# A change to a kernel

A Trainium2 kernel in raw Bass. Each change is traced through the code before it is run; then its result is given, and at the end why.

## The inputs

From the reference program:

~~~python
D_MODEL = 1024
BATCH = 1
SEQ = 256
DEPTH = 2
N_A_LAYERS = DEPTH // 2
N_B_LAYERS = DEPTH - N_A_LAYERS
N_DENSE = (DEPTH + 1) // 2
N_MOE = DEPTH // 2
HGRN_HEADS = 8
HGRN_HEAD_DIM = D_MODEL // HGRN_HEADS
HGRN_CHUNK = 64
NSA_HEADS = 16
NSA_KV_HEADS = 4
NSA_HPG = NSA_HEADS // NSA_KV_HEADS
NSA_HEAD_DIM = D_MODEL // NSA_HEADS
N_BRANCH = 3
CMP_BLOCK = 32
CMP_STRIDE = 16
CMP_HIDDEN = 256
SLC_BLOCK = 64
SLC_TOP = 16
WINDOW = 512
Q_BLOCK = 128
REL_BUCKETS = 32
REL_MAX_DIST = 2048
FFN_DIM = 2816
N_EXPERTS = 8
TOP_K = 2
EXPERT_DIM = 3584
NORM_EPS = 1e-6
NEG_INF = -1e30
FORCE_BONUS = 1e4
kernel_name = "hybrid_hgrn2_nsa_yoco_moe"
_drawn_inputs = setup_inputs
def setup_inputs(seed: int = 0) -> dict:
    key = jax.random.key(seed)
    ks = jax.random.split(key, 32)
    f32 = jnp.float32
    H, dh, G = NSA_HEADS, NSA_HEAD_DIM, NSA_KV_HEADS
    def nrm(k, shape, fan_in):
        return jax.random.normal(k, shape, f32) * fan_in ** -0.5
    def gain(k, shape):
        return 1.0 + 0.02 * jax.random.normal(k, shape, f32)
    return {
        'x': jax.random.normal(ks[0], (BATCH, SEQ, D_MODEL), f32),
        'norm_mix_g': gain(ks[1], (DEPTH, D_MODEL)),
        'norm_ffn_g': gain(ks[2], (DEPTH, D_MODEL)),
        'a_w_in': nrm(ks[3], (N_A_LAYERS, D_MODEL, 4 * D_MODEL), D_MODEL),
        'a_w_out': nrm(ks[4], (N_A_LAYERS, D_MODEL, D_MODEL), D_MODEL),
        'a_onorm_g': gain(ks[5], (N_A_LAYERS, HGRN_HEAD_DIM)),
        'lb_param': 0.1 * jax.random.normal(ks[6], (DEPTH, D_MODEL), f32),
        'kv_norm_g': gain(ks[7], (D_MODEL,)),
        'w_kv': nrm(ks[8], (D_MODEL, N_BRANCH * 2 * G * dh), D_MODEL),
        'k_norm_g': gain(ks[9], (N_BRANCH, dh)),
        'cmp_pos_k': 0.02 * jax.random.normal(ks[10], (CMP_BLOCK, dh), f32),
        'cmp_w1_k': nrm(ks[11], (CMP_BLOCK * dh, CMP_HIDDEN), CMP_BLOCK * dh),
        'cmp_w2_k': nrm(ks[12], (CMP_HIDDEN, dh), CMP_HIDDEN),
        'cmp_pos_v': 0.02 * jax.random.normal(ks[13], (CMP_BLOCK, dh), f32),
        'cmp_w1_v': nrm(ks[14], (CMP_BLOCK * dh, CMP_HIDDEN), CMP_BLOCK * dh),
        'cmp_w2_v': nrm(ks[15], (CMP_HIDDEN, dh), CMP_HIDDEN),
        'b_w_in': nrm(ks[16], (N_B_LAYERS, D_MODEL, H * dh + N_BRANCH * H), D_MODEL),
        'b_w_out': nrm(ks[17], (N_B_LAYERS, H * dh, D_MODEL), H * dh),
        'b_qnorm_g': gain(ks[18], (N_B_LAYERS, dh)),
        'rel_bias': 0.2 * jax.random.normal(ks[19], (REL_BUCKETS, H), f32),
        'ffn_w_gu': nrm(ks[20], (N_DENSE, D_MODEL, 2 * FFN_DIM), D_MODEL),
        'ffn_w_down': nrm(ks[21], (N_DENSE, FFN_DIM, D_MODEL), FFN_DIM),
        'moe_router': nrm(ks[22], (N_MOE, D_MODEL, N_EXPERTS), D_MODEL),
        'moe_w_gu': nrm(ks[23], (N_MOE, N_EXPERTS, D_MODEL, 2 * EXPERT_DIM), D_MODEL),
        'moe_w_down': nrm(ks[24], (N_MOE, N_EXPERTS, EXPERT_DIM, D_MODEL), EXPERT_DIM),
    }
def setup_inputs(seed=0):
    import zlib
    import numpy as np
    out = dict(_drawn_inputs(seed))
    spreads = {}
    factors = {'kv_norm_g': 5.87,
     'k_norm_g': 4.062,
     'cmp_pos_k': 22.76,
     'cmp_pos_v': 35.645,
     'b_qnorm_g': 3.703}
    for name, (base, spread) in spreads.items():
        noise = np.random.default_rng([zlib.crc32(name.encode()), seed]).standard_normal(out[name].shape)
        drawn = base * np.exp(spread * noise) if base else spread * noise
        out[name] = __import__('jax').numpy.asarray(drawn.astype(out[name].dtype))
    for name, factor in factors.items():
        out[name] = (out[name] * factor).astype(out[name].dtype)
    return out
~~~

## The kernel

This version passes the check below. Parts that the changes do not touch are left out, as marked.

~~~python
import math
from contextlib import ExitStack
import numpy as np
import concourse.bass as bass
from concourse import mybir
F32 = mybir.dt.float32
F32R = mybir.dt.float32r
I32 = mybir.dt.int32
U32 = mybir.dt.uint32
ALU = mybir.AluOpType
ACT = mybir.ActivationFunctionType
AX = mybir.AxisListType
P = 128
D = 1024
KC = D // P
T = 256
TT = T // P
BANKS = 8
RING, SLOT = 6, 2048
PAIRS = 3
HEADS_A = 8
CH = 32
NCH = T // CH
PER_TILE = NCH // TT
MID = CH // 2 - 1
FFN = 2816
# ... lines 27 to 29 left out
CMP, STRIDE, HID = 32, 16, 256
# ... lines 31 to 35 left out
E, ED = 8, 3584
EK = ED // P
TILE = 96
TURNS = -(-T // TILE)
ITEMS = 16
assert E + 2 * T // TILE < ITEMS and TURNS == 3
GROUPS = TILE // 32
WIDE = 1792
# ... lines 44 to 46 left out
PIECE = D // 4
# ... lines 48 to 52 left out
ITEM = tile_chunks("gate", 0) + tile_chunks("up", 0) + tile_chunks("gate", 1) + tile_chunks("dn", 0, range(KC // 2))
# ... lines 54 to 67 left out
def constants():
# ... lines 69 to 76 left out
    c["slots"] = np.tile(np.arange(TILE)[None, :], (P, 1))
# ... lines 78 to 84 left out
def layout(c):
    at, out = 0, {}
# ... lines 87 to 97 left out
ROW_O, ROW_Q, ROW_K, ROW_POS = 7 * KC, 7 * KC + 1, 7 * KC + 2, 7 * KC + 5
# ... lines 99 to 105 left out
    def job(name, bank=None, among=range(BANKS)):
# ... lines 107 to 124 left out
        for tt in range(TT):
# ... lines 126 to 131 left out
    for tt in range(TT):
# ... lines 133 to 163 left out
    for tt in ORDER:
# ... lines 165 to 193 left out
def stream_table():
# ... lines 195 to 204 left out
    raw, pair, slots, pairs = {}, {}, [0] * RING, [0] * PAIRS
# ... lines 206 to 213 left out
def trunk(nc, ins, out):
    J, JBASE, JTURN, JPER = job_table()
    HALVES, RAW, RAW_BASE, PAIR, PAIR_BASE = stream_table()
    CPOS, CWIDTH = layout(constants())
    ctx = ExitStack()
    with ctx:
        def sb(name, shape, dt=F32):
            return ctx.enter_context(nc.sbuf_tensor(name, shape, dt))
        def sem(name):
            return ctx.enter_context(nc.semaphore(name))
# ... lines 224 to 235 left out
        hT = sb("hT", [P, KC, T])
        xn = sb("xn", [P, KC, T])
# ... lines 238 to 252 left out
        ps = ctx.enter_context(nc.psum_tensor("ps", [P, BANKS, 512], F32))
# ... lines 254 to 256 left out
        def K(name):
            at, n = CPOS[name]
            return const[:, at:at + n]
        def area(at, *shape, parts=P):
            n = int(np.prod(shape))
            assert at + n <= AR, (at, n)
            v = arena[0:parts, at:at + n]
            if len(shape) == 1:
                return v
            letters = "abcd"[:len(shape)]
            return v.rearrange(f"p ({' '.join(letters)}) -> p {' '.join(letters)}",
                               **{x: s for x, s in zip(letters[1:], shape[1:])})
# ... lines 269 to 288 left out
        def state(g, a):
            if STATE_AT[g, a] is None:
                return xn[:, 2 * g - 2:2 * g, :].rearrange("p a t -> p (a t)").rearrange("p (h e) -> p h e", e=P)
# ... lines 292 to 297 left out
        OT = xn
# ... lines 299 to 312 left out
        GB = xn[:, KC - 1, :]
# ... lines 314 to 325 left out
        acc = area(2048, TT, D)
        x_rows, item_x = area(0, TT, D), area(8000, GROUPS, PIECE)
        squares = area(4096, 4, 512)
        tok_ssq, tok_rstd, tok_part = area(11122, 2, TT), area(11126, TT), area(11128, TT)
        XT = area(8768, GROUPS, KC, 32)
        SU = area(4096, GROUPS, QUARTER)
# ... lines 332 to 337 stand in the diff
        first_row, second_row = area(7472, E), area(7480, E)
        spare = area(7500, 1)
        row_f = area(7488, TT, 2)
        row_at = area(7492, TT, 2).bitcast(U32)
        third_row, row_turn = area(7512, E), area(7520, TT, E)
        row_gap, row_later = area(7504, TT, 1), area(7506, TT, 1)
# ... lines 344 to 348 left out
        tw = area(10116, TT, 3)
        oh = area(10122, TT, 2, E)
        mask, pos = area(10154, TT, E), area(10186, TT, E)
        cnt = area(10202, E)
# ... lines 353 to 358 left out
        bank_free = [sem(f"bank_free{b}") for b in range(BANKS)]
# ... lines 360 to 373 left out
        act_step, dve_step, pool_step = sem("act_step"), sem("dve_step"), sem("pool_step")
# ... lines 375 to 385 left out
        gelu_ready, sq_b, rs_b, norm_b, gates_ready = [sem(n) for n in ("gelu_ready", "sq_b", "rs_b", "norm_b", "gates_ready")]
        pc_shift, pc_exp, pc_ready = sem("pc_shift"), sem("pc_exp"), sem("pc_ready")
        row_max, exp_done, weight_ready, p_ready, pv_done = [sem(n) for n in ("row_max", "exp_done", "weight_ready", "p_ready", "pv_done")]
        top_diff, top_exp, top_sig, mask_ready = sem("top_diff"), sem("top_exp"), sem("top_sig"), sem("mask_ready")
        router_scaled, tok_squared, tok_rstd_ready = sem("router_scaled"), sem("tok_squared"), sem("tok_rstd_ready")
# ... lines 391 to 396 stand in the diff
        stored = sem("stored")
        def free_bank(eng, job):
            b, k = J[job]
            if k:
                eng.wait_ge(bank_free[b], k)
# ... lines 402 to 423 left out
        def make_hi(eng, name):
# ... lines 425 to 428 left out
            eng.activation(w_hi[:, m, :], src, ACT.Copy).then_inc(hi_ready[m], 1)
        def make_lo(eng, name):
            m, k = PAIR[name]
            eng.wait_ge(hi_ready[m], k + 1)
            eng.tensor_tensor(w_lo[:, m, :], ring[:, RAW[name][0], :], w_hi[:, m, :].bitcast(F32), ALU.subtract).then_inc(lo_ready[m], 1)
        def columns(part):
            return slice(part * 2048 // PARTS, (part + 1) * 2048 // PARTS)
# ... lines 436 to 484 left out
        def bank_count(name, i):
            b, k = JTURN[name]
            return b, JBASE[b] + k + i * JPER[b]
# ... lines 488 to 496 left out
        def _(sp):
# ... lines 498 to 512 left out
            def small_loads():
                def row_load(at, src):
                    sp.dma_start(rows[at:at + src.shape[0], 0:src.shape[1]], src).then_inc(rows_loaded, 16)
# ... lines 516 to 520 left out
                for half in range(2):
                    for at, src in ((ROW_Q, ins["b_qnorm_g"]), (ROW_K, ins["k_norm_g"])):
                        n = src.shape[0]
                        sp.dma_start(rows[at:at + n, DH * half:DH * half + DH], src).then_inc(rows_loaded, 16)
# ... lines 525 to 533 left out
            for n, name in enumerate(HALVES):
# ... lines 535 to 547 left out
                elif kind in ("ga", "up"):
                    at = (FFN if kind == "up" else 0) + 256 * c
                    sp.dma_start(by_cols, columns(gu, at, 256)).then_inc(slot_ready[s], 16)
                elif kind == "dn":
                    sp.dma_start(by_rows, down[256 * c:256 * c + 256, :].rearrange("(k p) n -> p k n", p=P)).then_inc(slot_ready[s], 16)
                elif kind in ("kv0", "k", "v"):
                    at = 512 * c + (256 if kind == "v" else 0) if kind != "kv0" else 256 * c
                    sp.dma_start(by_cols, columns(kv, at, 256)).then_inc(slot_ready[s], 16)
# ... lines 556 to 563 left out
            for n in range(E + 2 * T // TILE):
                sp.dma_start(item_rows.ap()[n], hT[0:TILE, 0:KC // 2, :].rearrange("p c t -> p (c t)")).then_inc(rows_set, 16)
            e_gu, e_down = ins["moe_w_gu"][0], ins["moe_w_down"][0]
            def load_item(i, e, slot_free):
                w_gu = e_gu[bass.ds(e, 1)].rearrange("o (p k) n -> p (o k) n", p=P)
                w_dn = e_down[bass.ds(e, 1)].rearrange("o (j p r) d -> p (o j) (r d)", j=TILES, p=P)
                for m, (kind, j, q) in enumerate(ITEM):
# ... lines 571 to 574 left out
                    else:
                        at = (ED if kind == "up" else 0) + WIDE * j
                        sp.dma_start(v, w_gu[:, q, at:at + WIDE]).then_inc(ready, 16)
# ... lines 578 to 592 left out
            n_items = sp.value_load(route[0:1, ITEMS:ITEMS + 1], min_val=E, max_val=ITEMS - 1)
# ... lines 594 to 597 left out
            for tt in range(TT):
                sp.wait_ge(combined, tt + 1)
                sp.dma_start(out[0, P * tt:P * tt + P, :], acc[:, tt, :]).then_inc(stored, 16)
            sp.wait_ge(stored, 16 * TT)
        @block.gpsimd
        def _(pool):
# ... lines 604 to 607 left out
            for b in range(4):
# ... lines 609 to 611 left out
                pool.tensor_scalar(v, v, -1.0, 1.0, ALU.mult, ALU.add).then_inc(k_ready, 1)
# ... lines 613 to 619 left out
            def add_squares(s):
                pool.wait_ge(squared, 4 * s)
                pool.tensor_tensor(xn[:, 0:4, :], xn[:, 0:4, :], xn[:, 4:8, :], ALU.add).then_inc(pool_added, 1)
                pool.wait_ge(pool_added, s)
                pool.tensor_tensor(xn[:, 0:2, :], xn[:, 0:2, :], xn[:, 2:4, :], ALU.add).then_inc(squares_added, 1)
# ... lines 625 to 630 left out
            pool.tensor_tensor(w_router[:, :, :], w_router[:, :, :], moe_gain.unsqueeze(2).to_broadcast([P, KC, E]), ALU.mult).then_inc(router_scaled, 1)
            pool.wait_ge(router_scaled, 1)
            mix_gain = cols[:, ROW_MIX + KC:ROW_MIX + 2 * KC]
            pool.tensor_tensor(w_gate[:, :, :], w_gate[:, :, :], mix_gain.unsqueeze(2).to_broadcast([P, KC, 3 * HB]), ALU.mult).then_inc(gate_folded, 1)
# ... lines 635 to 637 left out
            pool.dma_start(scratch.ap().rearrange("p h x -> h p x"),
                           biasrow[:, 0:row].unsqueeze(1).to_broadcast([HB, COPIES, row])).then_inc(rows_out, 16)
# ... lines 640 to 668 left out
            steps = [0]
            def link(ins_):
                steps[0] += 1
                ins_.then_inc(pool_step, 1)
                pool.wait_ge(pool_step, steps[0])
# ... lines 674 to 676 left out
            for tt in range(TT):
                pool.tensor_scalar(x_rows[:, tt, :], acc[:, tt, :], tok_rstd[:, tt:tt + 1], None, ALU.mult).then_inc(x_rows_ready, 1)
# ... lines 679 to 715 left out
            link(pool.tensor_tensor(earlier, earlier, row_gap, ALU.subtract))
            link(pool.tensor_tensor(later, later, row_gap, ALU.add))
            pool.tensor_copy(row_at, row_f).then_inc(row_index, 1)
            everything = item_rows.ap().rearrange("i p d -> (i p) d")
            pool.wait_ge(x_rows_ready, TT)
            pool.wait_ge(rows_set, 16 * (E + 2 * T // TILE))
            pool.wait_ge(row_index, 1)
# ... lines 723 to 727 left out
            link(pool.tensor_tensor(tw_gap, tw[:, :, 2:3], tw[:, :, 1:2], ALU.subtract))
            link(pool.tensor_tensor(tw_gap, tw_gap, row_later, ALU.mult))
            link(pool.tensor_tensor(tw[:, :, 1:2], tw[:, :, 1:2], tw_gap, ALU.add))
            pool.tensor_tensor(tw[:, :, 2:3], tw[:, :, 2:3], tw_gap, ALU.subtract).then_inc(row_index, 1)
            pool.memset(spare, 0.0).then_inc(rows_free, 1)
            pool.wait_ge(rows_free, 1)
            n_before_last = pool.value_load(route[0:1, ITEMS + 1:ITEMS + 2], min_val=E - 1, max_val=E + 2 * T // TILE - 1)
            pool.wait_ge(x_scattered, 16 * 2 * TT)
            def load_rows(i, src):
                pool.wait_ge(x_ready, i + 1)
                for n in range(4):
                    pool.dma_start(item_x[32 * n:32 * n + 32, :, :],
                                   src[:, :, PIECE * n:PIECE * n + PIECE].rearrange("o (a t) d -> t (o a) d", t=32)).then_inc(item_x_in, 16)
            def keep_rows(i):
                for n in range(2):
                    b, k = bank_count(("y", n), i)
                    pool.wait_ge(bank_free[b], k + 1)
                rows_i = item_rows.ap()[bass.ds(i, 1)]
                for n in range(4):
                    pool.dma_start(rows_i[:, :, PIECE * n:PIECE * n + PIECE].rearrange("o (a t) d -> t (o a) d", t=32),
                                   yt[32 * n:32 * n + 32, :, :]).then_inc(rows_kept, 16)
                pool.wait_ge(rows_kept, i * 64 + 64)
                pool.tensor_tensor(spare, spare, spare, ALU.add).then_inc(rows_free, 1)
            def rows_again(a):
                for tt in range(TT):
                    pool.indirect_dma_start(picked_rows[tt][a], None, everything,
                                            bass.IndirectOffsetOnAxis(row_at[:, tt, a:a + 1], 0)).then_inc(rows_back[2 * tt + a], 16)
            with pool.Fori(0, n_before_last) as i:
                load_rows(i, item_rows.ap()[bass.ds(i + 1, 1)])
                keep_rows(i)
# ... lines 758 to 764 stand in the diff
            tt, j = units[8 * n][0], n % 2
            act.activation(OT[:, 4 * j:4 * j + 4, P * tt:P * tt + P], ps[:, k, :].rearrange("p (c t) -> p c t", c=4),
                           ACT.Copy).then_inc(bank_free[k], 1)
        @block.scalar
        def _(act):
            steps = [0]
            def link(ins_):
                steps[0] += 1
                ins_.then_inc(act_step, 1)
                act.wait_ge(act_step, steps[0])
# ... lines 775 to 778 left out
            def scaled_hi(sources, gain):
                filled(act, (sources, 3))
                for b in range(4):
                    evacuated(act, (sources, b))
                    for c in (2 * b, 2 * b + 1):
                        last = act.activation(x_hi[:, T * c:T * c + T], hT[:, c, :], ACT.Copy, scale=cols[:, gain + c:gain + c + 1])
                    last.then_inc(x_hi_ready, 1)
            def square_all():
                for b in range(4):
                    act.activation(xn[:, 2 * b:2 * b + 2, :], hT[:, 2 * b:2 * b + 2, :], ACT.Square).then_inc(squared, 1)
# ... lines 789 to 797 left out
            def x_hi_of(v):
                act.activation(x_hi[:, v[0]], v[1], ACT.Copy).then_inc(x_hi_ready, 1)
# ... lines 800 to 825 left out
            for b in range(4):
                k = filled(act, ("i", b))
                act.activation(VA[:, :, 256 * b:256 * b + 256], ps[:, k, :].rearrange("p (a n) -> p a n", a=TT), ACT.Copy).then_inc(bank_free[k], 1)
# ... lines 829 to 842 left out
            def keys_out(a):
                act.wait_ge(ke_ready, 2 * a + 2)
                for tt in range(TT):
                    k = filled(act, ("KH", tt, a))
                    act.activation(KH[:, a, tt, :, :], ps[:, k, :].rearrange("p (h d) -> p h d", h=4), ACT.Copy).then_inc(bank_free[k], 1)
            def first_state(a):
                k = filled(act, ("U", 0, a, 0))
                act.activation(state(1, a), ps[:, k, :].rearrange("p (h e) -> p h e", e=P), ACT.Copy).then_inc(bank_free[k], 1)
# ... lines 851 to 891 left out
            for j in range(FFN // 256):
# ... lines 893 to 904 left out
                act.activation(hid[:, j % 2, 0, :], HF[:, j % 2, :], ACT.Copy).then_inc(hid_hi, 1)
# ... lines 906 to 961 left out
            act.activation(GH[:, :, :], turned_hid[:, :, 0:G * NCMP], ACT.Copy).then_inc(gelu_done, 1)
# ... lines 963 to 970 left out
            act.activation(KCT, ps[:, k, 0:G * NCMP], ACT.Copy).then_inc(bank_free[k], 1)
            for s in range(len(units) + LAG):
# ... lines 973 to 989 left out
                if 1 <= s <= len(units) and not both_on_pool(s - 1):
# ... lines 991 to 993 left out
                    act.activation(v, v, ACT.Copy, scale=RW[:, u, 0:1]).then_inc(p_ready, 1)
                if s >= LAG:
                    u = s - LAG
                    if units[u][0]:
# ... lines 998 to 1000 left out
                        act.activation(PTB[:, u % 4, :], ps[:, k, :], ACT.Copy).then_inc(bank_free[k], 1)
                    elif u % 2 == 1:
                        k = filled(act, ("PT", u - 1))
                        pv_release(act, u - 4)
                        act.activation(PTB[:, u % 4 - 1:u % 4 + 1, 0:T], ps[:, k, :].rearrange("p (u n) -> p u n", u=2), ACT.Copy).then_inc(bank_free[k], 1)
                    if u % 8 == 7 and u > 8:
                        heads_out(act, u // 8 - 1)
            for half in range(2):
                if half:
                    heads_out(act, 3)
                for b in (2 * half, 2 * half + 1):
                    for n in (half, half + 2):
                        evacuated(act, ("OT", n))
                    x_hi_of((slice(512 * b, 512 * b + 512), OT[:, 2 * b:2 * b + 2, :].rearrange("p c t -> p (c t)")))
# ... lines 1015 to 1018 left out
            def tokens_copied(n):
                act.activation(acc[:, n // 2, 512 * (n % 2):512 * (n % 2) + 512], ps[:, HTOK[n], :], ACT.Copy).then_inc(bank_free[HTOK[n]], 1)
# ... lines 1021 to 1029 left out
            steps[0] += TT
            act.wait_ge(act_step, steps[0])
# ... lines 1032 to 1034 left out
            act.activation(tw[:, :, 0:1], tw[:, :, 0:1], ACT.Exp, scale=-1.0).then_inc(top_exp, 1)
            act.wait_ge(small_loaded, 16 * 8)
            for n in range(2):
                filled(act, ("gather", n))
                for m in range(4):
                    c = 4 * n + m
                    last = act.activation(XT[:, :, c, :], ps[:, 6 + n, TILE * m:TILE * m + TILE].rearrange("p (a t) -> p a t", a=GROUPS),
                                          ACT.Copy, scale=x_gain[:, c:c + 1])
                last.then_inc(bank_free[6 + n], 1)
            act.activation(x_mark, eps[:, :], ACT.Copy).then_inc(x_ready, 1)
# ... lines 1045 to 1051 stand in the diff
                    for a in range(GROUPS):
# ... lines 1053 to 1058 stand in the diff
                    if n == 0:
# ... lines 1060 to 1065 stand in the diff
            def link(ins_):
                steps[0] += 1
                ins_.then_inc(dve_step, 1)
                dve.wait_ge(dve_step, steps[0])
            dve.memset(eps[:, :], EPS).then_inc(eps_set, 1)
            def residual_in(tt):
                for n in range(2):
                    k = filled(dve, ("xT", 2 * tt + n))
                    dve.tensor_copy(hT[:, 4 * n:4 * n + 4, P * tt:P * tt + P],
# ... lines 1075 to 1082 left out
            for c in range(KC):
                dve.wait_ge(x_hi_ready, c // 2 + 1)
                last = dve.scalar_tensor_tensor(x_lo[:, T * c:T * c + T], ps[:, 4 + c // 2, T * (c % 2):T * (c % 2) + T],
                                                cols[:, ROW_MIX + c:ROW_MIX + c + 1], x_hi[:, T * c:T * c + T].bitcast(F32),
                                                ALU.mult, ALU.subtract)
                if c % 2 == 1:
                    last.then_inc(x_lo_ready, 1)
            def x_lo_of(v):
                x_pieces[0] += 1
                dve.wait_ge(x_hi_ready, x_pieces[0])
                dve.tensor_tensor(x_lo[:, v[0]], v[1], x_hi[:, v[0]].bitcast(F32), ALU.subtract).then_inc(x_lo_ready, 1)
            x_pieces = [4]
            def input_lo(x):
                for b in range(4):
                    x_lo_of((slice(512 * b, 512 * b + 512), x[:, 2 * b:2 * b + 2, :].rearrange("p c t -> p (c t)")))
            def scaled_lo(gain):
                for b in range(4):
                    x_pieces[0] += 1
                    dve.wait_ge(x_hi_ready, x_pieces[0])
                    for c in (2 * b, 2 * b + 1):
                        last = dve.scalar_tensor_tensor(x_lo[:, T * c:T * c + T], hT[:, c, :], cols[:, gain + c:gain + c + 1],
                                                        x_hi[:, T * c:T * c + T].bitcast(F32), ALU.mult, ALU.subtract)
                    last.then_inc(x_lo_ready, 1)
            per_token = rstd[:, :].unsqueeze(1).to_broadcast([P, 2, T])
# ... lines 1107 to 1116 left out
            for h in range(HEADS_A):
                evacuated(dve, ("f", h // 2))
                dve.tensor_scalar(FG[:, h, :], FG[:, h, :], lbs[:, 2, h:h + 1], lbs[:, 1, h:h + 1], ALU.mult, ALU.add).then_inc(fgate_ready, 1)
# ... lines 1120 to 1125 left out
            for b in range(4):
                dve.wait_ge(logf_ready, b + 1)
                for h in (2 * b, 2 * b + 1):
                    dve.tensor_tensor_scan(BC[:, h, :], K("restart"), QM[:, h, :], 0.0, ALU.mult, ALU.add).then_inc(cum_ready, 1)
                dve.wait_ge(cum_ready, 2 * b + 2)
                v = slice(per * b, per * b + per)
                dve.tensor_sub(qm3[:, v, :], mids[:, v, :], mids[:, v, MID:MID + 1].to_broadcast([P, per, CH])).then_inc(mid_ready, 1)
                dve.tensor_sub(ke3[:, v, :], mids[:, v, CH - 1:CH].to_broadcast([P, per, CH]), mids[:, v, :]).then_inc(end_ready, 1)
# ... lines 1134 to 1142 left out
            def states(tt, a):
                dve.wait_ge(dec_ready, a + 1)
                for c in range(PER_TILE):
# ... lines 1146 to 1150 left out
                    for n in range(4):
                        at = (4 * a + n) * NCH + g
# ... lines 1153 to 1155 left out
            def gated_heads(b):
                a = b // 2
                evacuated(dve, ("g", b))
                for tt in range(TT):
                    k = filled(dve, ("O", tt, a))
                    for h in (2 * b, 2 * b + 1):
                        at = HEADS_A * tt + h
# ... lines 1163 to 1168 left out
            def heads_lo(b):
                x_pieces[0] += 1
                dve.wait_ge(x_hi_ready, x_pieces[0])
                dve.scalar_tensor_tensor(o_lo[:, 512 * b:512 * b + 512], ps[:, 6 + b % 2, :], cols[:, ROW_O:ROW_O + 1],
                                         o_hi[:, 512 * b:512 * b + 512].bitcast(F32), ALU.mult, ALU.subtract).then_inc(x_lo_ready, 1)
# ... lines 1174 to 1204 left out
            def residual(name):
                for b in range(4):
                    k = filled(dve, (name, b))
                    v = hT[:, 2 * b:2 * b + 2, :]
                    dve.tensor_tensor(v, v, ps[:, k, :].rearrange("p (c t) -> p c t", c=2), ALU.add).then_inc(bank_free[k], 1)
                    if (name, b) in PAIR and (name, b) != ("mixA", 3):
                        refill(make_lo, dve, (name, b))
                    if name == "mixB" and b == 2:
                        dve.wait_ge(tok_squared, 2)
                        dve.tensor_scalar(tok_part, tok_ssq[:, 0, :], 1.0 / D, EPS, ALU.mult, ALU.add).then_inc(tok_part_ready, 1)
# ... lines 1215 to 1219 left out
            for j in range(FFN // 256):
# ... lines 1221 to 1235 left out
                dve.tensor_tensor(hid[:, j % 2, 1, :], HF[:, j % 2, :], hid[:, j % 2, 0, :].bitcast(F32), ALU.subtract).then_inc(hid_lo, 1)
# ... lines 1237 to 1271 left out
            for s in range(2):
                dve.wait_ge(shifted, 16 * 8)
                for g in range(G):
                    src = X2[:, s, g, :]
                    src = bass.AP(src.tensor, src.offset, [src.ap[0], [2, CMP // 2], [STRIDE, NCMP]])
                    at = ROW_POS + s * CMP // 2
                    dve.tensor_tensor(RC[:, s, :, NCMP * g:NCMP * g + NCMP], src,
                                      cols[:, at:at + CMP // 2].unsqueeze(2).to_broadcast([P, CMP // 2, NCMP]),
                                      ALU.add).then_inc(rc_ready, 1)
# ... lines 1281 to 1291 left out
            def biased(s):
# ... lines 1293 to 1298 left out
                dve.tensor_tensor(lb, ps[:, k, 0:2 * w].rearrange("p (b t) -> p b t", b=2),
                                  BD[:, h:h + 1, T - w:T].to_broadcast([P, 2, w]), ALU.add).then_inc(bank_free[k], 1)
# ... lines 1301 to 1307 left out
            def cmp_scores(tt):
# ... lines 1309 to 1315 left out
                dve.tensor_tensor(pc[:, :, 0:reach], ps[:, k, 0:HB * NCMP].rearrange("p (h m) -> p h m", m=NCMP)[:, :, 0:reach],
                                  bass.AP(BD.tensor, BD.offset + ends, [BD.ap[0], [T, HB], [STRIDE, reach]]),
                                  ALU.add).then_inc(bank_free[k], 1)
                evacuated(dve, ("LC", tt))
                link(dve.reduce_max(mx, pc, AX.X))
                dve.tensor_sub(pc, pc, mx.unsqueeze(2).to_broadcast([P, HB, NCMP])).then_inc(pc_shift, 1)
            def cmp_weights(tt):
# ... lines 1323 to 1329 left out
                dve.tensor_tensor(pc, pc, wt.unsqueeze(2).to_broadcast([P, HB, NCMP]), ALU.mult).then_inc(pc_ready, 1)
# ... lines 1331 to 1368 left out
            dve.wait_ge(rows_set, 16 * (E + 2 * T // TILE))
# ... lines 1370 to 1378 left out
            link(dve.tensor_tensor(oh, K("experts").unsqueeze(1).unsqueeze(1).to_broadcast([P, TT, 2, E]),
                                   topf[:, :, 0:2].unsqueeze(3).to_broadcast([P, TT, 2, E]), ALU.is_equal))
            dve.tensor_tensor(mask, oh[:, :, 0, :], oh[:, :, 1, :], ALU.add).then_inc(mask_ready, 1)
            dve.wait_ge(mask_ready, 1)
            dve.wait_ge(tok_squared, 3)
            dve.tensor_copy(acc[:, 0, 512:D], ps[:, HTOK[1], :]).then_inc(bank_free[HTOK[1]], 1)
            k = filled(dve, ("rank",))
            r = ps[:, k, 0:TT * E].rearrange("p (a e) -> p a e", a=TT)
            link(dve.scalar_tensor_tensor(pos, r, 1.0, mask, ALU.add, ALU.mult))
            link(dve.tensor_scalar(pos, pos, 1.0, None, ALU.subtract))
            dve.tensor_copy(cnt, ps[:, k, TT * E:TT * E + E]).then_inc(bank_free[k], 1)
            evacuated(dve, ("rank",))
            dve.wait_ge(tok_rstd_ready, 1)
            for tt in range(TT):
                dve.tensor_scalar(sel[:, tt, :], K("slots"), pos[:, tt, 0:1], tok_rstd[:, tt:tt + 1], ALU.is_equal, ALU.mult).then_inc(sel_ready, 1)
            link(dve.tensor_tensor(tw[:, :, 0:1], top[:, :, 0:1], top[:, :, 1:2], ALU.subtract))
            dve.tensor_tensor(tw[:, :, 0:1], tw[:, :, 0:1], tok_rstd.unsqueeze(2), ALU.mult).then_inc(top_diff, 1)
            link(dve.memset(flag[:, 0:E], 1.0))
            for n in range(1, TURNS):
                link(dve.tensor_scalar(flag[:, E * n:E * n + E], cnt, float(TILE * n), None, ALU.is_gt))
            link(dve.tensor_tensor_scan(incl, K("ones")[:, 0:TURNS * E], flag, 0.0, ALU.mult, ALU.add))
            link(dve.tensor_scalar(cnt[:, 0:1], incl[:, TURNS * E - 1:TURNS * E], -1.0, None, ALU.add))
            dve.tensor_copy(route[:, ITEMS + 1:ITEMS + 2], cnt[:, 0:1])
            dve.tensor_copy(route[:, ITEMS:ITEMS + 1], incl[:, TURNS * E - 1:TURNS * E]).then_inc(counted, 1)
            dve.wait_ge(top_exp, 1)
            link(dve.tensor_scalar(tw[:, :, 1:2], tw[:, :, 0:1], 1.0, None, ALU.add))
            dve.reciprocal(tw[:, :, 1:2], tw[:, :, 1:2]).then_inc(top_sig, 1)
            dve.wait_ge(top_sig, 1)
            dve.tensor_tensor(tw[:, :, 2:3], tw[:, :, 0:1], tw[:, :, 1:2], ALU.mult).then_inc(top_sig, 1)
# ... lines 1408 to 1413 stand in the diff
                    for a in range(GROUPS):
                        b, k = bank_count(("gate", j, a), i)
                        dve.wait_ge(bank_free[b], k + 1)
                        b, k = bank_count(("up", j, a), i)
                        dve.wait_ge(bank_full[b], k + 1)
                        dve.tensor_tensor(SU[:, a, :], SU[:, a, :], ps[:, b, 0:QUARTER], ALU.mult).then_inc(bank_free[b], 1)
                    for a in range(GROUPS):
                        b, k = bank_count(("up", j, a), i)
                        dve.wait_ge(bank_free[b], k + 1)
                        last = dve.transpose(HT[j][:, a, :, :], SU[:, a, :].rearrange("p (f b) -> p b f", f=32))
                    last.then_inc(hidden_turned, 1)
                dve.wait_ge(item_x_in, i * 64 + 64)
                for a in range(GROUPS):
                    last = dve.transpose(XT[:, a, :, :], item_x[:, a, :].rearrange("p (f c) -> p c f", f=32))
# ... lines 1428 to 1445 stand in the diff
            def mm(o, w, x, start, stop, **kw):
                return pe.matmul(o, w, x, start=start, stop=stop, **kw)
            pe.wait_ge(ident_loaded, 16)
            pe.wait_ge(gains_loaded, 16)
            b = free_bank(pe, ("rows", 0))
            pe.transpose(ps[:, b, 0:2 * KC], rows[0:2 * KC, :], ident[0:2 * KC, 0:2 * KC]).then_inc(bank_full[b], 1)
            for tt in range(TT):
                pe.wait_ge(x_loaded[tt], 16)
                for n in range(2):
                    b = free_bank(pe, ("xT", 2 * tt + n))
                    for c in range(4):
                        last = pe.transpose(ps[:, b, P * c:P * c + P], x_in[:, tt, P * (4 * n + c):P * (4 * n + c) + P], ident)
                    last.then_inc(bank_full[b], 1)
            evacuated(pe, ("rows", 0))
            for tt in range(TT):
                pe.wait_ge(x_unit_ready, tt + 1)
                for n in range(4):
                    for c in range(2):
                        last = pe.transpose(ps[:, 4 + n, T * c + P * tt:T * c + P * tt + P],
                                            x_unit[:, tt, P * (2 * n + c):P * (2 * n + c) + P], ident)
                    if tt == TT - 1:
                        last.then_inc(unit_turned, 1)
            def keep_running(bank, n):
                for _ in range(n):
                    mm(ps[:, bank, 0:512], ident, const[:, 0:512], True, True)
            def token_product(b, tt, at, n, x, w, start, stop):
                for r in range(0, P, 32):
                    last = mm(ps[r:r + 32, b, at:at + n], x[:, P * tt + r:P * tt + r + 32], w, start, stop, skip_group_check=True)
                return last
            def norm_sum(s):
                b = free_bank(pe, ("sum", s))
                pe.wait_ge(squares_added, s)
                for c in range(2):
                    last = mm(ps[:, b, 0:T], ones, xn[:, c, :], c == 0, c == 1)
                if s == 2:
                    for tt in range(TT):
                        for c in range(2):
                            last = token_product(b, tt, T + tt, 1, xn[:, c, :], ones[:, 0:1], c == 0, c == 1)
                last.then_inc(bank_full[b], 1)
            def split_product(o, w, x, start, stop, **kw):
                mm(o, w[0], x[0], start, False, **kw)
# ... lines 1487 to 1493 left out
            def project(name, wait_x):
# ... lines 1495 to 1497 left out
                def sweep(weights, part, first, final):
                    for m in range(2):
                        for c in range(KC):
                            if wait_x and m == 0 and c % 2 == 0 and weights is w_hi:
# ... lines 1502 to 1530 left out
            pe.transpose(ps[:, b, 0:ROWS], rows[0:ROWS, :], ident[0:ROWS, 0:ROWS]).then_inc(bank_full[b], 1)
# ... lines 1532 to 1555 left out
            def chunk_scores():
# ... lines 1557 to 1560 left out
                for tt in range(TT):
                    for h in range(HEADS_A):
                        at = CH * (HEADS_A * tt + h)
# ... lines 1564 to 1574 left out
            def state_values(tt, a):
# ... lines 1576 to 1579 left out
                for n in range(4):
                    h = 4 * a + n
                    for c in chunks:
                        g = PER_TILE * tt + c
                        last = mm(ps[CH * c:CH * c + CH, b, P * n:P * n + P], QS[:, h, CH * g:CH * g + CH], state(g, a)[:, n, :], False, n == 3,
                                  skip_group_check=True)
# ... lines 1586 to 1656 left out
            mm(ps[0:HB, b, :], tb[:, :], OH[:, 0:2 * T], True, True).then_inc(bank_full[b], 1)
# ... lines 1658 to 1661 left out
            for br in (1, 2):
# ... lines 1663 to 1666 left out
                mm(ps[:, b, :], halves, ksq[br - 1], True, True).then_inc(bank_full[b], 1)
# ... lines 1668 to 1674 left out
            for n in range(4):
                pe.wait_ge(query_squared, n + 1)
                b = free_bank(pe, ("qsum", n))
                mm(ps[:, b, :], halves, qsq[:, 2 * n:2 * n + 2, :], True, True).then_inc(bank_full[b], 1)
# ... lines 1679 to 1702 left out
            def turned(u):
                tt = units[u][0]
                scaled = [both_on_pool(x) for x in range(u + 1)]
                if scaled.count(False):
                    pe.wait_ge(p_ready, scaled.count(False))
                pe.wait_ge(p2_ready, u + 1 + scaled.count(True))
                b = free_bank(pe, ("PT", u)) if turned_with(u) == u else J[("PT", turned_with(u))][0]
                for br in range(2):
                    for s in range(tt + 1):
                        at = P * ((tt + 1) * br + s) + T * (u - turned_with(u))
# ... lines 1713 to 1715 left out
            def values(u):
# ... lines 1717 to 1727 left out
                for br in range(2):
                    for s in range(tt + 1):
                        at = P * ((tt + 1) * br + s)
# ... lines 1731 to 1765 left out
            mm(ps[:, b, 0:G * NCMP], halves, kcsq, True, True).then_inc(bank_full[b], 1)
# ... lines 1767 to 1811 left out
            mm(ps[:, b, 2 * E:3 * E], ones, mask[:, 1, :], False, True, skip_group_check=True).then_inc(bank_full[b], 1)
# ... lines 1813 to 1826 left out
            def item_products(i):
                def free(name):
                    b, k = bank_count(name, i)
                    pe.wait_ge(bank_free[b], k)
                    return b
                def input_chunk(m, kind, j, c):
                    w = chunk_arrived(pe, m, i)
                    for a in range(GROUPS):
                        b = free((kind, j, a)) if c == 0 else JTURN[(kind, j, a)][0]
                        for n in range(4):
                            last = mm(ps[32 * n:32 * n + 32, b, 0:QUARTER], XT[:, a, c, :], w[:, QUARTER * n:QUARTER * n + QUARTER],
# ... lines 1838 to 1842 left out
                def down_row(j, r):
                    first, final = j == 0 and r == 0, j == TILES - 1 and r == ROWS_DN - 1
                    for a in range(GROUPS):
# ... lines 1846 to 1848 left out
                        at = PIECE * (a % 2)
                        for n in range(4):
                            q, piece = divmod(4 * r + n, PIECES)
                            w = chunk_slot(CHUNK_AT[("dn", j, q)])[0]
                            last = mm(ps[32 * n:32 * n + 32, b, at:at + PIECE], HT[j][:, a, r, :], w[:, PIECE * piece:PIECE * piece + PIECE],
                                      first and a % 2 == 0, final, skip_group_check=True)
                        if final and a:
                            last.then_inc(bank_full[b], 1)
                    if not final and any((4 * r + n) % PIECES == PIECES - 1 for n in range(4)):
                        last.then_inc(chunk_used, 1)
                pe.wait_ge(x_ready, i + 1)
                for m, (kind, j, q) in enumerate(ITEM):
                    if kind != "dn":
                        input_chunk(m, kind, j, q)
# ... lines 1863 to 1878 stand in the diff
    import concourse.bacc as _bacc
    from concourse import mybir as _mybir
    from concourse.bass_utils import run_bass_kernel_spmd as _run
    nc = _bacc.Bacc("TRN2", target_bir_lowering=False, num_devices=1)
    arrays, ins = {}, {}
# ... lines 1884 to 1893 left out
~~~

## The check

Each version is built for the chip and then run in the instruction-level simulator with its race detector on. The run must end, and the outputs must be finite and agree with the reference within bounds. A version can fail by a data race, a semaphore race, a deadlock, NaN or inf, wrong values, a read of memory that it has not written, or a refusal by the build. The simulator fills memory that was never written with NaN and refuses most reads of bytes that still belong to an earlier tile.

## Change 1, to the kernel above

~~~diff
--- before.py
+++ after.py
@@ -332,6 +332,10 @@
         HT = [between[:, j, 0:GROUPS * QUARTER].rearrange("p (a b t) -> p a b t", a=GROUPS, t=32) for j in range(TILES)]
         yt = area(6144, GROUPS, PIECE)
         x_mark = area(7536, 1)
+        last_at, in_rows = area(7540, TT, 1), area(7544, TT, 1)
+        last_base = area(7548, 1)
+        last_sel = [hT[:, 3 * tt:3 * tt + 3, :].rearrange("p c t -> p (c t)")[:, 0:GROUPS * P].rearrange("p (a n t) -> p a n t", a=GROUPS, n=4) for tt in range(TT)]
+        last_turned = xn[:, 0:GROUPS, :]
         sel = area(7168, TT, TILE)
         picked_rows = [[area(11400 + 2048 * a + D * tt, D) for a in range(2)] for tt in range(TT)]
         at_row, row_hit = area(7424, TT, E), area(7440, TT, 2, E)
@@ -391,6 +395,8 @@
         tok_part_ready = sem("tok_part_ready")
         counted, routed = sem("counted"), sem("routed")
         row_index, rows_kept, rows_free, x_scattered, rows_back, combined = sem("row_index"), sem("rows_kept"), sem("rows_free"), sem("x_scattered"), [sem(f"rows_back{n}") for n in range(2 * TT)], sem("combined")
+        last_sel_ready, last_sel_turned, last_sel_kept, last_added = [sem(n) for n in ("last_sel_ready", "last_sel_turned", "last_sel_kept", "last_added")]
+        rows_added, last_at_ready = sem("rows_added"), sem("last_at_ready")
         sel_ready, x_ready, x_rows_ready, item_x_in = [sem(n) for n in ("sel_ready", "x_ready", "x_rows_ready", "item_x_in")]
         more_ready = [sem(f"more_ready{s}") for s in range(DEEP - RING)]
         chunk_used, hidden_turned, x_turned = sem("chunk_used"), sem("hidden_turned"), sem("x_turned")
@@ -758,7 +764,6 @@
             pool.wait_ge(row_index, 2)
             load_rows(n_before_last, item_rows.ap()[bass.ds(n_before_last - 1, 1)])
             rows_again(0)
-            keep_rows(n_before_last)
             rows_again(1)
         def heads_out(act, n):
             k = filled(act, ("OT", n))
@@ -1045,7 +1050,7 @@
             act.preload_act_table_set("silu_and_others")
             act.wait_ge(counted, 1)
             n_items = act.value_load(route[0:1, ITEMS:ITEMS + 1], min_val=E, max_val=ITEMS - 1)
-            with act.Fori(0, n_items) as i:
+            def item_out(i):
                 for j in range(TILES):
                     if j:
                         act.wait_ge(hidden_turned, i * TILES + j)
@@ -1053,6 +1058,10 @@
                         b, k = bank_count(("gate", j, a), i)
                         act.wait_ge(bank_full[b], k + 1)
                         act.activation(SU[:, a, :], ps[:, b, 0:QUARTER], ACT.Silu).then_inc(bank_free[b], 1)
+                if i is FIRST:
+                    act.wait_ge(last_sel_turned, 1)
+                    act.activation(last_turned[:, 0:2, :], ps[:, 0, :].rearrange("p (a t) -> p a t", a=2), ACT.Copy)
+                    act.activation(last_turned[:, 2, :], ps[:, 1, 0:T], ACT.Copy).then_inc(last_sel_kept, 1)
                 for n in range(2):
                     b, k = bank_count(("y", n), i)
                     act.wait_ge(bank_full[b], k + 1)
@@ -1060,6 +1069,10 @@
                         kept(act, i)
                     groups = slice(0, 2) if n == 0 else slice(2, GROUPS)
                     act.activation(yt[:, groups, :], ps[:, b, 0:PIECE * (2 - n)].rearrange("p (a d) -> p a d", d=PIECE), ACT.Copy).then_inc(bank_free[b], 1)
+            FIRST = 0
+            item_out(FIRST)
+            with act.Fori(1, n_items) as i:
+                item_out(i)
         @block.vector
         def _(dve):
             steps = [0]
@@ -1408,6 +1421,15 @@
             for n in range(4):
                 evacuated(dve, ("htok", n))
             dve.wait_ge(counted, 1)
+            dve.wait_ge(row_index, 2)
+            link(dve.tensor_scalar(last_base, cnt[:, 0:1], float(TILE), None, ALU.mult))
+            link(dve.tensor_scalar(last_at, row_f[:, :, 1:2], last_base, None, ALU.subtract))
+            link(dve.tensor_scalar(in_rows, last_at, 0.0, None, ALU.is_lt))
+            slots = K("slots").rearrange("p (a t) -> p a t", a=GROUPS).unsqueeze(2).to_broadcast([P, GROUPS, 4, 32])
+            for tt in range(TT):
+                last = dve.tensor_scalar(last_sel[tt], slots, last_at[:, tt, :], tw[:, tt, 2:3], ALU.is_equal, ALU.mult)
+            link(last)
+            dve.tensor_tensor(tw[:, :, 2:3], tw[:, :, 2:3], in_rows, ALU.mult).then_inc(last_sel_ready, 1)
             n_items = dve.value_load(route[0:1, ITEMS:ITEMS + 1], min_val=E, max_val=ITEMS - 1)
             with dve.Fori(0, n_items) as i:
                 for j in range(TILES):
@@ -1428,18 +1450,17 @@
                 last.then_inc(x_turned, 1)
                 dve.wait_ge(x_turned, i + 1)
                 dve.tensor_tensor(XT, XT, x_gain[:, :].unsqueeze(1).unsqueeze(3).to_broadcast([P, GROUPS, KC, 32]), ALU.mult).then_inc(x_ready, 1)
-            dve.wait_ge(row_index, 2)
+            dve.wait_ge(last_sel_ready, 1)
             for a in range(2):
                 for tt in range(TT):
                     dve.wait_ge(rows_back[2 * tt + a], 16)
-                    if a:
-                        dve.wait_ge(dve_step, steps[0])
-                    last = dve.scalar_tensor_tensor(acc[:, tt, :], picked_rows[tt][a], tw[:, tt, a + 1:a + 2], acc[:, tt, :], ALU.mult, ALU.add)
-                    if a == 0:
-                        steps[0] += 1
-                        last.then_inc(dve_step, 1)
-                    else:
-                        last.then_inc(combined, 1)
+                    dve.wait_ge(rows_added, TT * a)
+                    dve.scalar_tensor_tensor(acc[:, tt, :], picked_rows[tt][a], tw[:, tt, a + 1:a + 2], acc[:, tt, :], ALU.mult, ALU.add).then_inc(rows_added, 1)
+            dve.wait_ge(rows_added, 2 * TT)
+            for tt in range(TT):
+                dve.wait_ge(last_added, tt + 1)
+                v = acc[:, tt, :].rearrange("p (n d) -> p n d", n=4)
+                dve.tensor_tensor(v, v, ps[:, 0:4, PIECE * tt:PIECE * tt + PIECE], ALU.add).then_inc(combined, 1)
         @block.tensor
         def _(pe):
             ident, ones, halves = K("ident"), K("ones"), K("halves")
@@ -1863,16 +1884,41 @@
                         continue
                     if q == 0:
                         pe.wait_ge(hidden_turned, i * TILES + j + 1)
+                        if j == 1 and i is FIRST:
+                            last_sel_turn()
                     chunk_arrived(pe, m, i)
                     for r in range(ROWS_DN):
                         if (4 * r + 3) // PIECES == q:
                             down_row(j, r)
+            def last_sel_turn():
+                pe.wait_ge(last_sel_ready, 1)
+                for a in range(2):
+                    evacuated_turn = bank_count(("gate", 1, a), FIRST)
+                    pe.wait_ge(bank_free[evacuated_turn[0]], evacuated_turn[1] + 1)
+                for a in range(GROUPS):
+                    for tt in range(TT):
+                        at = T * (a % 2) + P * tt
+                        last = pe.transpose(ps[:, a // 2, at:at + P], last_sel[tt][:, a, :, :].rearrange("p n t -> p (n t)"), ident)
+                last.then_inc(last_sel_turned, 1)
+            FIRST = 0
             for i in range(E - 1):
                 item_products(i)
+                if i == FIRST:
+                    pe.wait_ge(last_sel_kept, 1)
             pe.wait_ge(counted, 1)
             n_items = pe.value_load(route[0:1, ITEMS:ITEMS + 1], min_val=E, max_val=ITEMS - 1)
             with pe.Fori(E - 1, n_items) as i:
                 item_products(i)
+            for n in range(2):
+                b, count = bank_count(("y", n), n_items - 1)
+                pe.wait_ge(bank_free[b], count + 1)
+            for tt in range(TT):
+                for a in range(GROUPS):
+                    for n in range(4):
+                        r = slice(32 * n, 32 * n + 32)
+                        last = mm(ps[:, n, PIECE * tt:PIECE * tt + PIECE], last_turned[r, a, P * tt:P * tt + P], yt[r, a, :],
+                                  a == 0, a == GROUPS - 1, skip_group_check=True)
+                last.then_inc(last_added, 1)
 _OUT = (1, T, D)
 def kernel(**inputs):
     import numpy as _np
~~~

### Trace

1. The diff, in order.
 - Names: `last_at` (7540–7541), `in_rows` (7544–7545) and `last_base` (7548) in the arena; `last_sel[tt]` in hT chunks 3tt..3tt+2; `last_turned` in xn chunks 0..2.
 - Semaphores: four `last_*`, `rows_added` and `last_at_ready`. The last has no printed use.
 - Pool: `keep_rows(n_before_last)` is removed.
 - Act: the loop body becomes `item_out(i)`. Item 0 is peeled, copies PSUM banks 0 and 1 to `last_turned`, and the Fori starts at 1.
 - DVE before its loop: builds `last_sel` and masks `tw[:, :, 2:3]`.
 - DVE tail: `rows_added` replaces the step counting, then banks 0..3 are added into `acc`.
 - PE: `last_sel_turn` in item 0, then 24 closing matmuls into banks 0..3.

2. Does the removed `keep_rows` take a needed wait? It carried the y-bank waits, the `rows_kept` wait and a `rows_free` increment. The remaining keeps cover items 0..n_before_last-1, and each waits `rows_kept` at `i * 64 + 64`. `rows_again(1)` follows them on Pool, so every kept row has landed before it gathers. The last item's DRAM rows hold the initial hT fill or scattered x, which are finite, and they are multiplied by zero. Act's `kept` body is left out. The final y-bank waits on PE are supplied by the new lines `bank_count(("y", n), n_items - 1)`.

3. `rows_again(1)` now runs earlier, during the last item. It writes arena 13448–15495. Printed areas below it include `tok_ssq` at 11122 and `item_x` at 8000–8767, neither of which overlaps. Where the extra weight slots lie is left out, so no fault is shown here.

4. Is the new arena space free? `third_row` spans 7512–7519, `row_turn` 7520–7535, and `x_mark` is 7536. The new names occupy 7540–7548, below `item_x` at 8000. No printed area meets them.

5. Is the selection mathematically right? `cnt[:, 0:1]` is n_items-1. For n_items = 9, `last_base` is 8 * 96 = 768. A row index 768+s gives `last_at` = s, and earlier rows give a negative value, so `in_rows` is 1. Pool has already ordered `row_f` and `tw` so that column 1 (weight column 2) is the later row. A token's two rows belong to different experts, so only the later can be in the last item. `last_sel[tt]` is [P,3,4,32] = 384 elements out of 768. `slots` broadcasts 96 values to the same shape. The values agree.

6. Are same-engine dependences on DVE ordered? `last_base`, `last_at` and `in_rows` each go through `link`. The second `last_sel` write is linked before `tw` is overwritten, and the first precedes it on a strict FIFO. Pool's final `tw` write increments `row_index` to 2, which DVE waits for. `last_sel_ready` is awaited before `tw` is used as a scalar in the tail. This chain is closed.

7. Does writing `last_sel` into hT disturb an old reader? The SP fill reads hT chunks 0..3, and DVE has `dve.wait_ge(rows_set, 16 * (E + 2 * T // TILE))` earlier. The htok transposes are finished by `evacuated(dve, ("htok", n))`. Other uses of hT or xn as weight slots would be in left-out lines.

8. Can item 0 deadlock? PE stops at `last_sel_ready`. DVE gives it before entering its Fori, yet PE first needs `hidden_turned` 2, which DVE gives inside the loop, later in its order. So `last_sel_ready` is already 1. PE transposes and signals; Act waits `last_sel_turned`, copies, and increments `last_sel_kept`; PE waits for that only after item 0's down rows. Act then serves y. There is no cycle. In Python `0 is 0` holds for item 0, and a Fori index is not that object.

9. Are the transposes consistent? a=0 fills bank 0 columns 0–255, a=1 bank 0 columns 256–511, and a=2 bank 1 columns 0–255. Act reads exactly those. PE waits for the gate(1,0) and gate(1,1) banks; the job table that makes them 0 and 1 is left out. Act's first copy is covered by the increment on the second, on its FIFO.

10. Are the closing matmuls legal and correct? For n=2, partitions 64..95 of `last_turned` and `yt` meet, K=32 and N=256, and the output goes to bank 2. Each row tile has its own bank, so no two row tiles share one. `start` at a=0 clears bits only, and tt=0's sum is complete before tt=1 starts. `yt` was written before the y-bank frees that PE awaits. Pool's prior reads of `yt` ended with `rows_kept`. The values are right.

11. How does DVE's read of banks 0..3 order against PE? PE runs:
 - tt=0: 12 matmuls into `ps[:, 0:4]`, columns 0–255, the last incrementing `last_added` to 1.
 - tt=1: 12 matmuls into the same banks 0..3, columns 256–511, with no wait between them and tt=0.

 DVE runs `dve.wait_ge(last_added, tt + 1)`. At value 1 it reads `ps[:, 0:4, 0:256]`, across all partitions.

12. Is there a line that holds PE back until that read ends? The PE loop contains only `mm` and `last.then_inc(last_added, 1)`. DVE's increment is `combined`, which SP alone awaits. So none does.

13. Might DVE always arrive too late to overlap? Before this it needs `rows_back` and `rows_added` at 4. Those gathers are issued before the last item's output is complete, since the old keep is gone, so DVE is likely to be already waiting when `last_added` reaches 1. Even if late, no wait imposes that order.

14. Does disjointness of columns help? The Trainium skill's PSUM page says a TensorE write and a VectorE read in one bank and 32-partition quadrant at once collide, even on disjoint columns, and that guarding must be by bank and quadrant. Here all four quadrants of four banks are shared. For tt=1, `last_added` = 2 comes after all PE writes, so only the tt=0 read is exposed.

15. Weighing. Selection, masking, peeling and semaphore counts hold on the printed lines. Left open are the slot placement and the job table. The fault met first is DVE's tt=0 addition reading banks 0..3 while PE's tt=1 matmuls write them with nothing ordering the two. The forecast is a PSUM bank conflict reported as a race.

Verdict before the run: it fails with a data race (chance of passing: 17 in 100).

### Result

The version failed with a data race.

~~~text
PsumBankConflict: PSUM bank conflict (core 0): DVE READ(ps) and the earlier PE WRITE(ps) both use PSUM bank 0, partitions 0-31, and nothing orders them: the earlier instruction is PE instruction #9806 and engine DVE is only synchronized with PE instructions through #9797.
Prior Instruction I-14504 :  PE Matmult out=[dt.float32@ps_set+256:[[4096, 128], [1, 256]]] in=[dt.float32@arena_set+6656:[[15500, 32], [1, 256]], dt.float32@xn_set+640:[[2048, 32], [1, 128]]] start_tensor_calc=False stop_tensor_calc=True tile_size=(32, 128) tile_position=(0, 0) 
Current Instruction I-3516 : DVE TensorTensor wait:S[last_added]>=1 out=[dt.float32@arena_set+2048:[[15500, 128], [1, 1024]]] in=[dt.float32@arena_set+2048:[[15500, 128], [1, 1024]], dt.float32@ps_set:[[4096, 128], [512, 4], [1, 256]]] op=AluOpType.add  update:S[combined]++1
~~~

## Trying a fix

Steps 11 and 12 found this. DVE's I-3516 starts at `S[last_added]>=1`; PE's I-14504 writes `ps_set+256`, tt=1's columns of bank 0, and DVE knows PE only through #9797, before #9806. The first addition must also wait for tt=1's matmuls.

~~~diff
--- before.py
+++ after.py
@@ -1459,5 +1459,5 @@
             dve.wait_ge(rows_added, 2 * TT)
             for tt in range(TT):
-                dve.wait_ge(last_added, tt + 1)
+                dve.wait_ge(last_added, TT)
                 v = acc[:, tt, :].rearrange("p (n d) -> p n d", n=4)
                 dve.tensor_tensor(v, v, ps[:, 0:4, PIECE * tt:PIECE * tt + PIECE], ALU.add).then_inc(combined, 1)
~~~

PE increments `last_added` once per tt, so the count reaches `TT` = 2, after the last of the 24 matmuls and before either DVE read of banks 0..3. PE waits for nothing from these additions, so no cycle arises. The two column halves both survive, because the second `start` clears bits and not data. What remains is a wrong value or a later race on left-out lines, such as the slot placement, that this conflict hid. Chance of passing: 87 in 100.

The patched version passed the check.

The run confirms that waiting for `TT` orders both additions after all 24 closing matmuls; the patched version was not run on a chip. This cures the fault and keeps the change, but gives up the overlap of tt=0's addition with tt=1's matmuls. The cause's "must also wait for tt=1's matmuls" is too strong: PE could instead wait for `combined` to reach 1 before tt=1's matmuls.

## Why change 1 failed

The deciding rule is on the Trainium skill's PSUM page: accesses by two engines are guarded by bank and quadrant, so disjoint columns do not help. Before the change DVE's tail read only SBUF (the rows that the gathers brought back, `tw` and `acc`), and PE issued nothing after its Fori. By the same page an overlap on the chip raises `PSUM_COLLISION`, and colliding reads mostly get wrong data, so the kernel's result can be wrong on a chip too; it was not run there.

The trace in hindsight. The forecast before the first run was right. Steps 11, 12 and 14 decided it, and they hold. Steps 3, 7 and 9 left slot placement and the job table to lines left out, and step 2 left the body of `kept`. The patched version keeps those parts unchanged, so in the simulator none of them fails the check. Step 13's likely early arrival of DVE is not timed by the message, which reports missing order only.

To carry over. When a producer signals one half of a PSUM result and goes on to the next half, check that the next writes use other banks or other quadrants than the released read, or that a wait separates them, since separate columns of one bank and quadrant do not keep two engines apart.
